# A change to a kernel

A Trainium2 kernel in raw Bass. Each change is traced through the code before it is run; then its result is given, and at the end why.

## The inputs

From the reference program:

~~~python
D_MODEL = 1024
BATCH = 1
SEQ = 1024
DEPTH = 1
ATTN_HEADS = 8
ATTN_KV_HEADS = 2
ATTN_HEAD_DIM = 64
WINDOW = 128
ATTN_BLOCK = 128
ROPE_THETA = 10000.0
DN_HEADS = 4
DN_HEAD_DIM = 128
DN_CONV = 4
DN_CHUNK = 64
ATTN_Q = ATTN_HEADS * ATTN_HEAD_DIM
ATTN_KV = ATTN_KV_HEADS * ATTN_HEAD_DIM
DN_DIM = DN_HEADS * DN_HEAD_DIM
MIX_WIDTH = ATTN_Q + DN_DIM
SPLITS = (ATTN_Q, ATTN_KV, ATTN_KV, DN_DIM, DN_DIM, DN_DIM, DN_HEADS, DN_HEADS, DN_DIM)
IN_WIDTH = ATTN_Q + 2 * ATTN_KV + 4 * DN_DIM + 2 * DN_HEADS
PEER_HEADS = 8
PEER_N_KEYS = 128
PEER_N_EXPERTS = PEER_N_KEYS * PEER_N_KEYS
PEER_QUERY_DIM = 256
PEER_TOPK = 16
PEER_TOKEN_BLOCK = 128
DEEPNORM_ALPHA = (2.0 * DEPTH) ** 0.25
DEEPNORM_BETA = (8.0 * DEPTH) ** -0.25
LN_EPS = 1e-5
RMS_EPS = 1e-6
L2_EPS = 1e-6
NEG_INF = -1e30
kernel_name = 'hymba_swa_sink_gdn_peer_deepnorm'
_drawn_inputs = setup_inputs
def setup_inputs(seed: int = 0) -> dict:
    key = jax.random.key(seed)
    ks = jax.random.split(key, 20)
    f32 = jnp.float32
    nrm = lambda k, shape, std: jax.random.normal(k, shape, f32) * std
    x = nrm(ks[0], (BATCH, SEQ, D_MODEL), 1.0)
    positions = jnp.broadcast_to(jnp.arange(SEQ, dtype=jnp.int32)[None, :], (BATCH, SEQ))
    w_in = nrm(ks[1], (D_MODEL, IN_WIDTH), D_MODEL ** -0.5)
    attn_sinks = nrm(ks[2], (ATTN_HEADS,), 0.5)
    conv_w = nrm(ks[3], (DN_CONV, 3 * DN_DIM), DN_CONV ** -0.5)
    a_log = jnp.log(jax.random.uniform(ks[4], (DN_HEADS,), f32, 1.0, 16.0))
    dt = jnp.exp(jax.random.uniform(ks[5], (DN_HEADS,), f32, math.log(1e-3), math.log(1e-1)))
    dt_bias = dt + jnp.log(-jnp.expm1(-dt))
    dn_norm_g = 1.0 + nrm(ks[6], (DN_HEAD_DIM,), 0.02)
    w_out = nrm(ks[7], (MIX_WIDTH, D_MODEL), MIX_WIDTH ** -0.5 * DEEPNORM_BETA)
    ln1_g = 1.0 + nrm(ks[8], (D_MODEL,), 0.02)
    ln1_b = nrm(ks[9], (D_MODEL,), 0.02)
    peer_w_query = nrm(ks[10], (D_MODEL, PEER_HEADS * PEER_QUERY_DIM), D_MODEL ** -0.5)
    peer_sub_keys = nrm(ks[11], (PEER_HEADS, 2, PEER_N_KEYS, PEER_QUERY_DIM // 2), (PEER_QUERY_DIM // 2) ** -0.5)
    peer_u = nrm(ks[12], (PEER_N_EXPERTS, D_MODEL), D_MODEL ** -0.5)
    peer_v = nrm(ks[13], (PEER_N_EXPERTS, D_MODEL), DEEPNORM_BETA)
    ln2_g = 1.0 + nrm(ks[14], (D_MODEL,), 0.02)
    ln2_b = nrm(ks[15], (D_MODEL,), 0.02)
    return {'x': x, 'positions': positions, 'w_in': w_in, 'attn_sinks': attn_sinks,
            'conv_w': conv_w, 'a_log': a_log, 'dt_bias': dt_bias, 'dn_norm_g': dn_norm_g,
            'w_out': w_out, 'ln1_g': ln1_g, 'ln1_b': ln1_b, 'peer_w_query': peer_w_query,
            'peer_sub_keys': peer_sub_keys, 'peer_u': peer_u, 'peer_v': peer_v,
            'ln2_g': ln2_g, 'ln2_b': ln2_b}
def setup_inputs(seed=0):
    import zlib
    import numpy as np
    out = dict(_drawn_inputs(seed))
    spreads = {}
    factors = {'attn_sinks': 8.0, 'dn_norm_g': 3.142, 'ln2_g': 2.875, 'ln2_b': 2.865}
    for name, (base, spread) in spreads.items():
        noise = np.random.default_rng([zlib.crc32(name.encode()), seed]).standard_normal(out[name].shape)
        drawn = base * np.exp(spread * noise) if base else spread * noise
        out[name] = __import__('jax').numpy.asarray(drawn.astype(out[name].dtype))
    for name, factor in factors.items():
        out[name] = (out[name] * factor).astype(out[name].dtype)
    return out
~~~

## The kernel

This version passes the check below. Parts that the changes do not touch are left out, as marked.

~~~python
import math
from contextlib import ExitStack
import numpy as np
import concourse.bass as bass
from concourse import mybir
from concourse.alu_op_type import AluOpType as ALU
ACT = mybir.ActivationFunctionType
AX = mybir.AxisListType
F32, I32, U32 = mybir.dt.float32, mybir.dt.int32, mybir.dt.uint32
P = 128
SEQ, D = 1024, 1024
NB = SEQ // P
KT = D // P
HEADS, KV, HD = 8, 2, 64
GROUP = HEADS // KV
HALF = HD // 2
DH, DK = 4, 128
CHUNK = 64
TAPS = 4
PH, KEYS, TOPK = 8, 128, 16
LISTS = 2 * PH
SLOTS = PH * TOPK
# ... lines 23 to 26 left out
W = 256
IN_CHUNKS = (HEADS * HD + 2 * KV * HD + 4 * DH * DK) // W
OUT_CHUNKS = D // W
Q_CHUNKS = LISTS * P // W
CHUNKS = IN_CHUNKS + OUT_CHUNKS + Q_CHUNKS
# ... lines 32 to 38 stand in the diff
EARLY = 2 + RING * 2 * D // (KT * W)
TWO_PI = (6.28125, 2029.0 / 2 ** 20, 2 * math.pi - 6.28125 - 2029.0 / 2 ** 20)
# ... lines 41 to 49 left out
def constants():
# ... lines 51 to 55 left out
    parts = {
# ... lines 57 to 62 left out
        "iota": row(np.arange(TOPK)),
        "freq": row(np.float32(10000.0) ** (-np.arange(HALF, dtype=np.float32) / np.float32(HALF))),
        "eps_ln": full(LN_EPS), "eps_rms": full(RMS_EPS), "eps_l2": full(L2_EPS),
        "ln_qscale": full(math.log(DK ** -0.5)),
# ... lines 67 to 90 stand in the diff
    def __init__(self, sem, per_block, before):
        self.sem, self.per_block, self.before = sem, per_block, before
    def at(self, n, k):
        assert k + self.before > 0
        return self.sem, n * self.per_block + (k + self.before)
def build(nc, io):
    ctx = ExitStack()
    with ctx:
        def sb(name, cols, dt=F32, parts=P):
            return ctx.enter_context(nc.sbuf_tensor(name, [parts, cols], dt))
        def sem(name):
            return ctx.enter_context(nc.semaphore(name))
        def signal(name, per_block=1, before=0):
            return Signal(sem(name), per_block, before)
        bank = [ctx.enter_context(nc.psum_tensor(f"bank{i}", [P, 512], F32)) for i in range(6)]
# ... lines 106 to 129 left out
        o_cat = sb("o_cat", D)
        oT = sb("oT", KT * P)
        xT = o_cat
        x1 = sb("x1", D)
        x_pair = sb("x_pair", 2 * D)
        gate_used = sb("gate_used", SLOTS)
        expert_used = sb("expert_used", SLOTS, U32)
# ... lines 137 to 139 left out
        gate = sb("gate", SLOTS)
# ... lines 141 to 146 left out
        def col(i, k=1):
            return small[:, i:i + k]
        def over_cols(ap, k):
            return ap.unsqueeze(2).to_broadcast([P, ap.shape[1], k])
# ... lines 151 to 155 left out
        S_LN1, S_OUT = 120, 200
        S_GM, S_GS, S_GR = 160, 168, 176
# ... lines 158 to 164 stand in the diff
        setup_steps = sem("setup_steps")
# ... lines 166 to 171 left out
        chunk_used = signal("chunk_used", CHUNKS, before=1)
        att_copied = signal("att_copied", 2)
        conv_copied = signal("conv_copied", 3)
        z_copied = signal("z_copied", 1)
# ... lines 176 to 192 left out
        norms = signal("norms", 2)
# ... lines 194 to 206 left out
        aT = signal("aT", 1)
# ... lines 208 to 228 left out
        root = signal("root", 2)
        root_out = signal("root_out", 1)
        dn_out = signal("dn_out", 1)
        o_T = signal("o_T", 2)
        o_Tc = signal("o_Tc", 2)
        residual = signal("residual", 1)
        ln1_rows = signal("ln1_rows", 2)
        ln2_rows = signal("ln2_rows", 2)
        var_ready = signal("var_ready", 1)
        var_out = signal("var_out", 1)
        x1_ready = signal("x1_ready", 1)
        x1_T = signal("x1_T", 2)
        x1_Tc = signal("x1_Tc", 2)
# ... lines 242 to 250 stand in the diff
        weighted = signal("weighted", SLOTS)
        rows_staged = signal("rows_staged", 1, before=1)
# ... lines 253 to 268 stand in the diff
        vrows = v_rows[:, :].rearrange("p (s c) -> p s c", s=2)
        ring3 = ring[:, :].rearrange("p (r c) -> p r c", r=RING)
# ... lines 271 to 285 left out
        top_v, top_p, pos_hi, pos_lo, pos_u, pos_v = top[0], top[1].bitcast(U32), top[2], top[3], top[4].bitcast(U32), top[5].bitcast(U32)
# ... lines 287 to 298 left out
        def alone(eng):
            eng.sem_inc(passed, 1)
        @block.sync
        def _(sp):
# ... lines 303 to 307 left out
            for c in range(1, CHUNKS):
                if c == IN_CHUNKS:
                    sp.dma_start(x1[:, :], io["x"][0]).then_inc(x_loaded.sem, 16)
                if c in KEPT:
                    sp.dma_start(kept_chunk(c), io["weights"][c]).then_inc(kept_in[KEPT.index(c)], 16)
                    continue
                s = STREAMED.index(c)
                if s >= EARLY:
                    sp.wait_ge(*chunk_used.at(0, STREAMED[s - EARLY] + 1))
                sp.dma_start(early_place(s), io["weights"][c]).then_inc(early_in[s % EARLY], 16)
            for i in range(2):
                sp.sem_inc(chunk_in[i].sem, chunk_in[i].per_block)
            with sp.Fori(1, NB) as n:
                sp.wait_ge(*o_T.at(n - 1, 2))
                alone(sp)
                sp.dma_start(xT[:, :], io["xT"][bass.ds(n, 1), :, :].rearrange("n p c -> (n p) c")).then_inc(xT_in.sem, 16)
                for s, c in enumerate(STREAMED):
                    if c == IN_CHUNKS + 2:
                        sp.wait_ge(*rows_staged.at(n, 0))
                        alone(sp)
                        sp.dma_start(x1[:, :], io["x"][bass.ds(n, 1), :, :].rearrange("n p c -> (n p) c")).then_inc(x_loaded.sem, 16)
                    sp.wait_ge(*chunk_used.at(n, STREAMED[s - 2] + 1 if s > 1 else 0))
                    alone(sp)
                    sp.dma_start(chunk[s % 2][:, :], io["weights"][c]).then_inc(chunk_in[s % 2].sem, 16)
            sp.wait_ge(*stored.at(NB, 0))
        def ring_free(j):
            before = j - RING if j >= RING else (SLOTS - 1 - (SLOTS - 1 - j) % RING) - SLOTS
            return before + 1
        def arrived(j):
            return 16 * (j // RING + 1)
        @block.gpsimd
# ... lines 339 to 346 stand in the diff
            def gather(j):
                alone(pool)
                pool.indirect_dma_start(
# ... lines 350 to 356 stand in the diff
            gathers(0, RING)
# ... lines 358 to 360 left out
        def _(pe):
# ... lines 362 to 378 left out
            def tokens_out(n, c, out, act, early):
# ... lines 380 to 382 left out
                mm.then_inc(chunk_used.sem, 1)
            def channels_out(n, c, outs, act, early):
# ... lines 385 to 388 left out
                mm.then_inc(chunk_used.sem, 1)
            def each_head(out, lhsT, rhs):
                for h in range(DH):
                    hs = slice(h * P, (h + 1) * P)
# ... lines 393 to 398 left out
            pe.sem_inc(chunk_used.sem, 1)
            pe.sem_inc(added.sem, RING)
            def ln_row(banks, row, done):
# ... lines 402 to 404 left out
                mm.then_inc(done.sem, 1)
            def in_chunk(n, c, early=False):
# ... lines 407 to 409 left out
                if c == 1:
                    tokens_out(n, 1, bank[5][:, W:2 * W], xTv, early)
                if c == 2:
                    if early:
                        pe.wait_ge(setup_in, setup)
# ... lines 415 to 420 stand in the diff
                        pe.wait_ge(*att_copied.at(n, 1))
                    if c == 7:
                        pe.wait_ge(*att_copied.at(n, 2))
                    channels_out(n, c, [bank[(4, 5, 3)[t]][:, (2 * i + j) * P:(2 * i + j + 1) * P] for j in range(2)], xTv, early)
# ... lines 425 to 438 stand in the diff
                mark("rope")
                mark("gates")
                mark("taps1")
                pe.wait_ge(*att_Tc.at(n, 3))
                pe.wait_ge(*z_copied.at(n, 1))
                pe.wait_ge(*conv_copied.at(n, 3))
# ... lines 445 to 534 left out
                for c in range(2):
                    rows = slice(c * CHUNK, (c + 1) * CHUNK)
# ... lines 537 to 544 left out
                    for h in range(DH):
                        hs = slice(h * P, (h + 1) * P)
                        mm = pe.matmul(bank[bk][:, hs], tile(A_KDEC)[rows, hs], tile(A_VN)[rows, hs], start=True, stop=True)
                    mm.then_inc(kv_done.sem, 1)
                    for h in range(DH):
                        hs = slice(h * P, (h + 1) * P)
# ... lines 551 to 561 left out
                for i in range(2):
                    turn_each(bank[3 + i], o_cat[:, i * 512:(i + 1) * 512]).then_inc(o_T.sem, 1)
                mark("o_T")
# ... lines 565 to 572 stand in the diff
                mark("x1_T")
                pe.wait_ge(*x1_Tc.at(n, 2))
                def query_chunks(i):
# ... lines 576 to 581 stand in the diff
                    pe.wait_ge(*queries_c.at(n, i + 1))
# ... lines 583 to 597 left out
                mark("sel0")
                score_keys(2)
                mark("rest0")
# ... lines 601 to 606 stand in the diff
                        in_chunk(n + 1, c)
                    mark(name)
                for name in AFTER_IN:
                    mark(name)
            def experts(n, last):
                for q in range(taken[0], last):
                    if q == 0:
                        pe.wait_ge(*sums_read.at(n, 0))
                    for j in (2 * q, 2 * q + 1):
                        pe.wait_ge(*gathered[j % RING].at(n, arrived(j)))
                    pe.wait_ge(*diag_ready.at(n, 2 * q + 2))
                    for i in range(2):
                        for c in range(2):
                            j = 2 * q + c
                            mm = pe.matmul(expert_sum[i][c * SPAN:(c + 1) * SPAN, :],
                                           diag[:, (j % DIAGS) * SPAN:(j % DIAGS + 1) * SPAN],
                                           ring3[:, j % RING, D + i * 512:D + (i + 1) * 512],
                                           start=(q == 0), stop=(q == PAIRS - 1), tile_position=(0, c * SPAN))
# ... lines 625 to 654 stand in the diff
            steps = [0]
            def then(n, ins):
                steps[0] += 1
                ins.then_inc(act_done.sem, 1)
                act.wait_ge(*act_done.at(n, steps[0]))
            act.sem_inc(key_scores_c.sem, 1)
            act.dma_start(positions_in, io["positions"]).then_inc(setup_in, 16)
            act.dma_start(conv_w[:, :], io["conv_w"]).then_inc(setup_in, 16)
            for dst, src in ((neg_a, "a_log"), (dt_b, "dt_bias"), (norm_g, "dn_norm_g"), (sinks, "attn_sinks")):
                act.dma_start(dst[:, :], io[src].partition_broadcast(P)).then_inc(setup_in, 16)
            act.wait_ge(setup_in, setup)
            act.activation(neg_a[:, :], neg_a[:, :], ACT.Exp).then_inc(neg_a_ready, 1)
# ... lines 667 to 669 left out
            def conv_part(n, t):
                act.wait_ge(*chunk_used.at(n, 5 + 2 * t))
                if t == 0:
                    act.wait_ge(*conv_tail.at(n, 0))
                act.copy(conv3[:, DH * t:DH * (t + 1), TAPS - 1:TAPS - 1 + P], by_head(bank[(4, 5, 3)[t]][:, :])).then_inc(conv_copied.sem, 1)
            def first_taps(n, tiles):
                for t in tiles:
                    act.wait_ge(*conv_copied.at(n, t // DH + 1))
                    act.activation(convo[:, t, :], conv3[:, t, 0:P], ACT.Copy, scale=conv_w[:, t * TAPS:t * TAPS + 1]).then_inc(tap0.sem, 1)
            def in_out(n, c):
                if c == 1:
                    act.wait_ge(*chunk_used.at(n, 2))
# ... lines 682 to 691 left out
            def mix(n, mark, onward=True):
# ... lines 693 to 742 left out
                act.activation(col(S_KD, DH), col(S_KD, DH), ACT.Exp).then_inc(kd_exp.sem, 1)
# ... lines 744 to 762 left out
                for c in range(2):
                    rows = slice(c * CHUNK, (c + 1) * CHUNK)
                    mark(("ws0", "ws1")[c])
                    act.wait_ge(*o_done.at(n, c + 1))
                    act.copy(tile(A_O)[rows, :], bank[2][rows, :]).then_inc(o_copied.sem, 1)
                    mark(("kv0", "kv1")[c])
                act.wait_ge(*o_ms.at(n, 1))
# ... lines 770 to 784 stand in the diff
                mark("x1_T")
                def queries_out(i):
                    act.wait_ge(*chunk_used.at(n, IN_CHUNKS + OUT_CHUNKS + 2 * (i + 1)))
                    act.copy(tile(A_QP + i % 2), bank[i % 2][:, :]).then_inc(queries_c.sem, 1)
# ... lines 789 to 794 stand in the diff
                queries_out(1)
                mark("top0")
                key_scores_out(1)
                mark("more0")
                queries_out(2)
# ... lines 800 to 805 stand in the diff
                mark("top1")
                for c, name in enumerate(NEXT_IN):
                    if onward:
                        in_out(n + 1, c)
# ... lines 810 to 823 stand in the diff
                    for j in pair:
                        act.activation(h_raw[:, j:j + 1], h_raw[:, j:j + 1], ACT.Copy, scale=gate_used[:, j:j + 1]).then_inc(weighted.sem, 1)
                    for j in pair:
                        act.wait_ge(*weighted.at(n, j + 1))
# ... lines 828 to 857 stand in the diff
            steps = [0]
            setup_step = setup_steps
            def then(n, ins):
                steps[0] += 1
                ins.then_inc(dve_done.sem, 1)
                dve.wait_ge(*dve_done.at(n, steps[0]))
            count = [0]
            def first(ins):
                count[0] += 1
                ins.then_inc(setup_step, 1)
                dve.wait_ge(setup_step, count[0])
            tt, ts, stt = dve.tensor_tensor, dve.tensor_scalar, dve.scalar_tensor_tensor
            dve.memset(state[:, :], 0.0).then_inc(state_new.sem, 1)
# ... lines 871 to 877 stand in the diff
            pos = small[:, 0:NB]
# ... lines 879 to 899 left out
            first(ts(neg_a[:, :], neg_a[:, :], -1.0, None, ALU.mult))
            dve.wait_ge(tables, 2)
            def refine(then, y, v, eps, t):
                then(tt(t, y, y, ALU.mult))
# ... lines 904 to 927 stand in the diff
            hot = arena[:, A_HOT * 512:(A_HOT + 2) * 512].rearrange("p (h k i) -> p h k i", h=4, k=TOPK)
            tv = top_v.rearrange("p (h k) -> p h k", h=PH)
            gt = gate[:, :].rearrange("p (h k) -> p h k", h=PH)
# ... lines 931 to 951 left out
            def conv_taps(n, k):
                for t in range(3 * DH):
                    if k == 1:
                        dve.wait_ge(*tap0.at(n, t + 1))
                    else:
# ... lines 957 to 963 stand in the diff
                then(n, ts(col(S_NX, DH), col(S_AX, DH), -1.0, None, ALU.mult))
# ... lines 965 to 973 left out
                tt(rot[:, :, 0:HALF], rtmp[0], rtmp[1], ALU.subtract).then_inc(roped.sem, 1)
                tt(rot[:, :, HALF:HD], rtmp[2], rtmp[3], ALU.add).then_inc(roped.sem, 1)
# ... lines 976 to 987 left out
                for i in range(4):
                    dve.wait_ge(*scored.at(n, i + 1))
                    stt(out=by_head(tile(A_P + i), 2), in0=by_head(bank[2 + i][:, :], 2), scalar=HD ** -0.5,
                        in1=over_heads(mask[:, :], 2), op0=ALU.mult, op1=ALU.add).then_inc(masked.sem, 1)
# ... lines 992 to 1006 left out
                then(n, dve.reciprocal(col(S_RIN, HEADS), col(S_DEN, HEADS)))
                mark("turn_p")
                dve.wait_ge(*probs_T.at(n, 4))
# ... lines 1010 to 1016 stand in the diff
                mark("norms")
                dve.wait_ge(*gc_copied.at(n, 2))
                then(n, tt(by_head(tile(A_DD)), by_head(bank[0][:, :]), over_cols(col(S_GC, DH), P), ALU.subtract))
# ... lines 1020 to 1022 left out
                tt(col(S_KD, DH), col(S_GL, DH), col(S_GC, DH), ALU.subtract).then_inc(kd_pre.sem, 1)
# ... lines 1024 to 1035 left out
                tt(by_head(tile(A_KBG)), by_head(bank[3][:, :]), over_cols(col(S_BG, DH), P), ALU.mult).then_inc(scaled.sem, 1)
                tt(by_head(tile(A_KDEC)), by_head(bank[3][:, :]), over_cols(col(S_KD, DH), P), ALU.mult).then_inc(scaled.sem, 1)
                mark("kk")
                dve.wait_ge(*aT.at(n, 1))
                tt(by_head(tile(A_NT)), by_head(bank[0][:, :]), over_heads(C["same16"], DH), ALU.mult).then_inc(nT_ready.sem, 1)
                dve.wait_ge(*nT_ready.at(n, 1))
                stt(out=by_head(tile(A_R)), in0=by_head(tile(A_NT)), scalar=-1.0, in1=over_heads(C["ident"], DH),
                    op0=ALU.mult, op1=ALU.add).then_inc(x0_ready.sem, 1)
# ... lines 1044 to 1062 left out
                for m, b in enumerate((1, 5)):
                    mark(("turn32", "turn64")[m])
                    dve.wait_ge(*merge.at(n, m + 1))
                    tt(tile(A_R), tile(A_R), bank[b][:, :], ALU.subtract).then_inc(merged.sem, 1)
# ... lines 1067 to 1069 left out
                for c in range(2):
                    rows = slice(c * CHUNK, (c + 1) * CHUNK)
                    dve.wait_ge(*solved_copied.at(n, 1))
                    dve.wait_ge(*w_state.at(n, c + 1))
                    tt(tile(A_VN)[rows, :], tile(A_U)[rows, :], bank[bw][rows, :], ALU.subtract).then_inc(v_new.sem, 1)
# ... lines 1075 to 1078 left out
                    for h in range(DH):
                        hs = slice(h * P, (h + 1) * P)
# ... lines 1081 to 1091 left out
                dve.wait_ge(*root.at(n, 1))
                refine(lambda ins: then(n, ins), col(S_RT, DH), col(S_SS, DH), RMS_EPS, col(S_RT + 4, DH))
# ... lines 1094 to 1111 stand in the diff
                    then(n, sixteen_best(n, best_v, best_i, [arena[:, A_S * 512 + l * KEYS:A_S * 512 + (l + 1) * KEYS] for l in range(4 * i, 4 * i + 4)], 4 * i,
                                         lambda: mark(f"top{i}")))
                    keys_of = slice(4 * i * TOPK, 4 * (i + 1) * TOPK)
                    dve.tensor_copy(best_if[:, keys_of], best_i[:, keys_of])
                    mark(f"more{i}")
                    pair = (2 * i, 2 * i + 1)
                    cands = [arena[:, A_CAND * 512 + h * 256:A_CAND * 512 + (h + 1) * 256] for h in pair]
                    for h, cd in zip(pair, cands):
                        ins = tt(cd.rearrange("p (a b) -> p a b", a=TOPK), bv[:, h, 0, :].unsqueeze(2).to_broadcast([P, TOPK, TOPK]),
# ... lines 1121 to 1128 stand in the diff
                    then(n, ts(pos_v[:, two], top_p[:, two], TOPK - 1, None, ALU.bitwise_and))
                    dve.tensor_copy(pos_hi[:, two], pos_u[:, two])
# ... lines 1131 to 1136 left out
                    for side, h in sides:
                        ins = tt(hot[:, 2 * side + h % 2], hot[:, 2 * side + h % 2], bi[:, h, side, :].unsqueeze(1).to_broadcast([P, TOPK, TOPK]), ALU.mult)
                    then(n, ins)
                    for side, pos_s in enumerate((pos_hi, pos_lo)):
# ... lines 1141 to 1155 stand in the diff
                for s in range(2):
# ... lines 1157 to 1171 stand in the diff
                ins.then_inc(rows_staged.sem, 1)
            def experts(n, first, last):
                if first == 0:
                    dve.wait_ge(*rows_staged.at(n, 1))
                for q in range(first, last):
                    for j in (2 * q, 2 * q + 1):
# ... lines 1178 to 1226 stand in the diff
def by_partition(a):
    return np.ascontiguousarray(a.reshape(-1, P, a.shape[1]).transpose(1, 0, 2)).reshape(P, -1)
def kernel(**inputs):
# ... lines 1230 to 1234 left out
    qkv, dn = HEADS * HD + 2 * KV * HD, DH * DK
# ... lines 1236 to 1253 left out
    io = {k: nc.dram_tensor(f"in_{k}", v.shape, mybir.dt.from_np(v.dtype), kind="ExternalInput").ap() for k, v in arrays.items()}
    io["out"] = nc.dram_tensor("out_0", (NB, P, D), F32, kind="ExternalOutput").ap()
# ... lines 1256 to 1258 left out
~~~

## The check

Each version is built for the chip and then run in the instruction-level simulator with its race detector on. The run must end, and the outputs must be finite and agree with the reference within bounds. A version can fail by a data race, a semaphore race, a deadlock, NaN or inf, wrong values, a read of memory that it has not written, or a refusal by the build. The simulator fills memory that was never written with NaN and refuses most reads of bytes that still belong to an earlier tile.

## Change 1, to the kernel above

~~~diff
--- before.py
+++ after.py
@@ -32,7 +32,7 @@
 RING = 8
 PAIRS = SLOTS // 2
 SPAN = P // 2
-STAGED = 112
+PART = SLOTS // 4
 DIAGS = 4
 KEPT = (0, 1, IN_CHUNKS, IN_CHUNKS + 1)
 STREAMED = [c for c in range(CHUNKS) if c not in KEPT]
@@ -67,24 +67,28 @@
         "halves": (i % SPAN) == np.arange(SPAN)[None, :],
     }
     return np.concatenate([np.asarray(parts[k], np.float32) for k in CONSTS], axis=1)
-STEPS = dict(
+EARLIER = dict(
     rope=1, gates=1, taps1=1, scores=2, taps2=1, softmax=1, turn_p=1, att_o=2,
-    norms=2, decay=2, kk=1, aT=1, pow2=2, pow4=2, pow8=1, prod3=1, turn32=2, merge32=1, turn64=1,
-    merge64=1, solve=2, ws0=1, kv0=2, ws1=1, kv1=1, dn=2, o_T=1, out0=2, out1=1, x1_T=1, qu0=1,
-    top0=1, more0=1, sel0=1, rest0=1, pick0=1, top1=1, more1=1, sel1=1, rest1=1, pick1=1,
-    top2=1, more2=1, sel2=1, rest2=1, pick2=1, top3=1, more3=1, sel3=1, rest3=1, pick3=1,
+    norms=2, decay=2, kk=1, aT=1, pow2=2, pow4=1, pow8=1, prod3=1, turn32=1, merge32=1, turn64=1,
+    merge64=1, solve=2, ws0=1, kv0=2, ws1=1, kv1=1, dn=2, o_T=1, out0=1, out1=1, out2=1, out3=1,
+    scale1=1, shift1=1, x1_T=1, half_q=1, qu0=1, top0=1, more0=1, sel0=1, rest0=1, pick0=1,
 )
 NEXT_IN = ("more1", "sel1", "rest1", "pick1", "top2", "more2", "sel2", "rest2", "pick2", "top3", "more3")
 AFTER_IN = ("sel3", "rest3", "pick3")
-assert 2 * sum(STEPS.values()) >= STAGED + RING
+OWN = {name: 1 for name in ("top1",) + NEXT_IN + AFTER_IN}
+assert sum(EARLIER.values()) + sum(OWN.values()) == PAIRS and 2 * sum(OWN.values()) <= PART
 class Marks:
-    def __init__(self, pairs=None, behind={}):
-        self.names, self.pairs, self.behind, self.done = list(STEPS), pairs, behind, 0
+    def __init__(self, earlier=None, own=None, behind={}):
+        self.names, self.behind = list(EARLIER) + list(OWN), behind
+        self.earlier, self.own, self.done = earlier, own, sum(OWN.values())
     def __call__(self, name):
         assert self.names.pop(0) == name
-        if self.pairs:
-            self.pairs(self.done, self.done + STEPS[name])
-            self.done += STEPS[name]
+        if name == "top1":
+            self.done = 0
+        pairs, count = (self.own, OWN[name]) if name in OWN else (self.earlier, EARLIER[name])
+        if pairs:
+            pairs(self.done, self.done + count)
+        self.done += count
         if name in self.behind:
             self.behind[name]()
 class Signal:
@@ -158,7 +162,6 @@
         S_RT = 184
         setup_in = sem("setup_in")
         late_in = sem("late_in")
-        first_staged = sem("first_staged")
         kept_in = [sem(f"kept_in{i}") for i in range(len(KEPT))]
         early_in = [sem(f"early_in{i}") for i in range(EARLY)]
         passed = sem("passed")
@@ -242,9 +245,10 @@
         queries_c = signal("queries_c", 4)
         key_scores = signal("key_scores", 4)
         key_scores_c = signal("key_scores_c", 4, before=1)
-        best_sub = signal("best_sub", 1)
-        best_exp = signal("best_exp", 1)
-        chosen = signal("chosen", 2, before=1)
+        best_sub = signal("best_sub", 2)
+        best_exp = signal("best_exp", 2)
+        gates_out = signal("gates_out", 2)
+        late_gates = signal("late_gates", 1)
         gathered = [signal(f"gathered{i}", 16 * len(range(i, SLOTS, RING))) for i in range(RING)]
         dotted = signal("dotted", SLOTS)
         gelued = signal("gelued", PAIRS)
@@ -253,16 +257,16 @@
         diag_ready = signal("diag_ready", SLOTS)
         added = signal("added", SLOTS, before=RING)
         sums_read = signal("sums_read", 1, before=1)
-        out_ready = signal("out_ready", 1, before=2)
-        staged = signal("staged", 2)
+        out_ready = signal("out_ready", 1, before=1)
+        staged = signal("staged", 4)
         stored = signal("stored", 16, before=32)
-        DVE_STEPS, ACT_STEPS, LN_STEPS = 91, 6, 7
+        DVE_STEPS, ACT_STEPS, LN_STEPS = 94, 6, 7
         dve_done = signal("dve_done", DVE_STEPS)
         act_done = signal("act_done", ACT_STEPS)
         dve_out_done = signal("dve_out_done", LN_STEPS)
         act_out_done = signal("act_out_done", 1)
         LN1_G, LN1_B = (bank[0], bank[1]), (bank[5], bank[2])
-        LN2_G, LN2_B = (bank[4], bank[5]), (bank[2], bank[3])
+        LN2_G, LN2_B = (bank[0], bank[1]), (bank[2], bank[4])
         conv3 = conv_in[:, :].rearrange("p (t c) -> p t c", t=3 * DH)
         convo = conv[:, :].rearrange("p (t c) -> p t c", t=3 * DH)
         keysT = k_keys[0:HD, :].rearrange("p (g c) -> p g c", g=KV)
@@ -339,8 +343,8 @@
         def _(pool):
             def gathers(n, first=0):
                 for j in range(first, SLOTS):
-                    if j in (first, STAGED):
-                        pool.wait_ge(*staged.at(n, 1 + (j == STAGED)))
+                    if j % PART == 0:
+                        pool.wait_ge(*staged.at(n, 1 + j // PART))
                         alone(pool)
                     pool.wait_ge(*added.at(n, ring_free(j)))
                     gather(j)
@@ -350,7 +354,7 @@
                     out=ring[:, (j % RING) * 2 * D:(j % RING + 1) * 2 * D], out_offset=None, in_=io["uv"],
                     in_offset=bass.IndirectOffsetOnAxis(ap=expert_used[:, j:j + 1], axis=0),
                 ).then_inc(gathered[j % RING].sem, 16)
-            pool.wait_ge(first_staged, 1)
+            pool.wait_ge(*staged.at(0, 1))
             for j in range(RING):
                 pool.wait_ge(*chunk_used.at(0, 1 + max(c for s, c in enumerate(STREAMED) if s % EARLY == 2 + j)))
                 gather(j)
@@ -415,6 +419,8 @@
                     for k in range(KT):
                         pe.matmul(bank[3][:, W:W + 2 * DH], xTv[:, k, :], ba[:, k, :], start=(k == 0), stop=(k == KT - 1))
                     tokens_out(n, 2, bank[3][:, 0:W], xTv, early)
+                if c == 3 and not early:
+                    pe.wait_ge(*out_ready.at(n - 1, 0))
                 if 3 <= c < 9:
                     t, i = (c - 3) // 2, (c - 3) % 2
                     if c == 5:
@@ -425,14 +431,12 @@
                 if c >= 9:
                     pe.wait_ge(*conv_copied.at(n, 1))
                     tokens_out(n, c, bank[4][:, (c - 9) * W:(c - 8) * W], xTv, early)
-            def mix(n, mark, early=False, onward=True):
+            def mix(n, mark, turn_over, early=False, onward=True):
                 pe.wait_ge(*roped.at(n, 2))
                 alone(pe)
                 for h in range(HEADS):
                     mm = pe.transpose(bank[h // 4][0:HD, (h % 4) * P:(h % 4 + 1) * P], rot[:, h, :], ident)
                 mm.then_inc(att_T.sem, 1)
-                pe.wait_ge(*out_ready.at(n, -1))
-                alone(pe)
                 for g in range(KV):
                     mm = pe.transpose(bank[2][0:HD, g * P:(g + 1) * P], rot[:, HEADS + g, :], ident)
                 mm.then_inc(att_T.sem, 1)
@@ -565,8 +569,9 @@
                 pe.wait_ge(*o_Tc.at(n, 2))
                 for c in range(OUT_CHUNKS):
                     tokens_out(n, IN_CHUNKS + c, bank[3 + c // 2][:, (c % 2) * W:(c % 2 + 1) * W], oTv, early)
-                    if c % 2:
-                        mark(f"out{c // 2}")
+                    mark(f"out{c}")
+                mark("scale1")
+                mark("shift1")
                 pe.wait_ge(*x1_ready.at(n, 1))
                 for i in range(2):
                     turn_each(bank[3 + i], x1[:, i * 512:(i + 1) * 512]).then_inc(x1_T.sem, 1)
@@ -576,6 +581,8 @@
                     if i >= 2:
                         pe.wait_ge(*queries_c.at(n, i - 1))
                     for c in (2 * i, 2 * i + 1):
+                        if c == 1:
+                            mark("half_q")
                         b = bank[i % 2]
                         channels_out(n, IN_CHUNKS + OUT_CHUNKS + c, [b[:, (2 * (c % 2) + j) * P:(2 * (c % 2) + j + 1) * P] for j in range(2)], oTv, early)
                 def score_keys(i):
@@ -601,6 +608,7 @@
                 query_chunks(3)
                 mark("pick0")
                 score_keys(3)
+                turn_over(n)
                 mark("top1")
                 for c, name in enumerate(NEXT_IN):
                     if onward:
@@ -625,30 +633,25 @@
                             if i == 1:
                                 mm.then_inc(added.sem, 1)
                 taken[0] = last
-            def second_norm_rows(n, onward):
+            def second_norm_rows(n):
                 pe.wait_ge(*key_scores_c.at(n, 4))
-                if onward:
-                    pe.wait_ge(*conv_copied.at(n + 1, 3))
-                    pe.wait_ge(*z_copied.at(n + 1, 1))
                 ln_row(LN2_G, 2, ln2_rows)
                 ln_row(LN2_B, 3, ln2_rows)
+            def turn_over(n):
+                experts(n - 1, PAIRS)
+                second_norm_rows(n)
+                taken[0] = 0
             taken = [0]
             for c in range(IN_CHUNKS):
                 in_chunk(0, c, early=True)
-            mix(0, Marks(), early=True)
+            mix(0, Marks(own=lambda a, b: experts(0, b - 1)), lambda n: None, early=True)
+            after_own = taken[0]
             with pe.Fori(1, NB - 1) as n:
-                taken[0] = 0
-                mix(n, Marks(lambda a, b: experts(n - 1, b - 1)))
-                second_norm_rows(n, True)
-                experts(n - 1, PAIRS)
-            taken[0] = 0
-            mix(NB - 1, Marks(lambda a, b: experts(NB - 2, b - 1)), onward=False)
-            second_norm_rows(NB - 1, False)
-            experts(NB - 2, PAIRS)
-            taken[0] = 0
-            experts(NB - 1, RING)
-            pe.wait_ge(*out_ready.at(NB - 2, 1))
-            second_norm_rows(NB - 1, False)
+                mix(n, Marks(lambda a, b: experts(n - 1, b - 1), lambda a, b: experts(n, b - 1)), turn_over)
+                assert taken[0] == after_own
+            mix(NB - 1, Marks(lambda a, b: experts(NB - 2, b - 1), lambda a, b: experts(NB - 1, b - 1)), turn_over, onward=False)
+            pe.wait_ge(*out_ready.at(NB - 1, 0))
+            second_norm_rows(NB - 1)
             experts(NB - 1, PAIRS)
         @block.scalar
         def _(act):
@@ -770,15 +773,18 @@
                 then(n, act.activation(col(S_RT, DH), col(S_SS, DH), ACT.Ln, bias=C["eps_rms"]))
                 act.activation(col(S_RT, DH), col(S_RT, DH), ACT.Exp, scale=-0.5).then_inc(root.sem, 1)
                 mark("dn")
+                act.wait_ge(*stored.at(n, -16))
                 for i in range(2):
                     act.wait_ge(*o_T.at(n, i + 1))
                     act.copy(oT[:, i * 512:(i + 1) * 512], bank[3 + i][:, :]).then_inc(o_Tc.sem, 1)
                 mark("o_T")
-                mark("out0")
+                for c in range(OUT_CHUNKS):
+                    mark(f"out{c}")
                 act.wait_ge(*var_ready.at(n, 1))
                 then(n, act.activation(col(S_LN1), col(S_LN1 + 3), ACT.Ln, bias=C["eps_ln"]))
                 act.activation(col(S_LN1), col(S_LN1), ACT.Exp, scale=-0.5).then_inc(root.sem, 1)
-                mark("out1")
+                mark("scale1")
+                mark("shift1")
                 for i in range(2):
                     act.wait_ge(*x1_T.at(n, i + 1))
                     act.copy(oT[:, i * 512:(i + 1) * 512], bank[3 + i][:, :]).then_inc(x1_Tc.sem, 1)
@@ -789,6 +795,10 @@
                 def key_scores_out(i):
                     act.wait_ge(*key_scores.at(n, i + 1))
                     act.copy(tile(A_S + i), bank[2][:, :]).then_inc(key_scores_c.sem, 1)
+                def exponents(part, heads):
+                    act.wait_ge(*best_sub.at(n, part))
+                    act.activation(gate[:, heads], gate[:, heads], ACT.Exp).then_inc(best_exp.sem, 1)
+                mark("half_q")
                 queries_out(0)
                 key_scores_out(0)
                 mark("qu0")
@@ -800,6 +810,7 @@
                 mark("sel0")
                 key_scores_out(2)
                 mark("rest0")
+                exponents(1, slice(0, PART))
                 queries_out(3)
                 mark("pick0")
                 key_scores_out(3)
@@ -810,14 +821,15 @@
                     mark(name)
                 for name in AFTER_IN[:-1]:
                     mark(name)
-                act.wait_ge(*best_sub.at(n, 1))
-                act.activation(gate[:, :], gate[:, :], ACT.Exp).then_inc(best_exp.sem, 1)
+                exponents(2, slice(PART, SLOTS))
                 mark("pick3")
             def experts(n, first, last):
                 if first == 0:
                     act.wait_ge(*rows_staged.at(n, 1))
                 for q in range(first, last):
                     pair = (2 * q, 2 * q + 1)
+                    if pair[0] == PART:
+                        act.wait_ge(*late_gates.at(n, 1))
                     act.wait_ge(*dotted.at(n, 2 * q + 2))
                     act.activation(h_raw[:, pair[0]:pair[1] + 1], h_raw[:, pair[0]:pair[1] + 1], ACT.Gelu).then_inc(gelued.sem, 1)
                     act.wait_ge(*gelued.at(n, q + 1))
@@ -828,30 +840,29 @@
                         act.wait_ge(*added.at(n, j - DIAGS + 1))
                         act.activation(diag[:, (j % DIAGS) * SPAN:(j % DIAGS + 1) * SPAN], C["halves"], ACT.Copy,
                                        scale=h_raw[:, j:j + 1]).then_inc(diag_ready.sem, 1)
-            def finish(n):
+            def second_root(n):
                 act.wait_ge(*var_out.at(n, 1))
                 act.activation(col(S_OUT), col(S_OUT + 3), ACT.Ln, bias=C["eps_ln"]).then_inc(act_out_done.sem, 1)
                 act.wait_ge(*act_out_done.at(n, 1))
                 act.activation(col(S_OUT), col(S_OUT), ACT.Exp, scale=-0.5).then_inc(root_out.sem, 1)
+            def store(n):
                 act.wait_ge(*out_ready.at(n, 1))
-                act.dma_start(io["out"][bass.ds(n, 1), :, :].rearrange("n p c -> (n p) c"), o_cat[:, :]).then_inc(stored.sem, 16)
+                act.dma_start(io["out"][bass.ds(n, 1), :, :].rearrange("n p c -> (n p) c"), oT[:, :]).then_inc(stored.sem, 16)
+            def marks(n):
+                return Marks(lambda a, b: experts(n - 1, a, b), lambda a, b: experts(n, a, b),
+                             {"top1": lambda: second_root(n - 1), "pick1": lambda: store(n - 1)})
             def late_loads():
                 act.dma_start(sub_keys[:, :], io["sub_keys"]).then_inc(late_in, 16)
                 act.dma_start(k_keys[LN_ROWS, :], io["ln_rows"]).then_inc(late_in, 16)
             for c in range(IN_CHUNKS):
                 in_out(0, c)
-            mix(0, Marks(behind={"gates": late_loads}))
+            mix(0, Marks(own=lambda a, b: experts(0, a, b), behind={"gates": late_loads}))
             with act.Fori(1, NB - 1) as n:
-                marks = Marks(lambda a, b: experts(n - 1, a, b))
-                mix(n, marks)
-                experts(n - 1, marks.done, PAIRS)
-                finish(n - 1)
-            marks = Marks(lambda a, b: experts(NB - 2, a, b))
-            mix(NB - 1, marks, onward=False)
-            experts(NB - 2, marks.done, PAIRS)
-            finish(NB - 2)
-            experts(NB - 1, 0, PAIRS)
-            finish(NB - 1)
+                mix(n, marks(n))
+            mix(NB - 1, marks(NB - 1), onward=False)
+            experts(NB - 1, sum(OWN.values()), PAIRS)
+            second_root(NB - 1)
+            store(NB - 1)
             assert steps[0] == ACT_STEPS, steps
         @block.vector
         def _(dve):
@@ -871,7 +882,7 @@
             dve.memset(k_keys[0:HD, :], 0.0)
             dve.memset(v_rows[:, :], 0.0).then_inc(att_kept.sem, 1)
             dve.memset(conv_in[:, :], 0.0).then_inc(conv_tail.sem, 1)
-            for unused in (rows_staged, sums_read, chosen, out_ready):
+            for unused in (rows_staged, sums_read, out_ready):
                 dve.sem_inc(unused.sem, unused.before)
             dve.wait_ge(setup_in, setup)
             first(dve.memset(mask[:, 0:P], NEG))
@@ -904,24 +915,26 @@
                 then(stt(out=t, in0=v, scalar=eps, in1=t, op0=ALU.add, op1=ALU.mult))
                 then(ts(t, t, -0.5, 1.5, ALU.mult, ALU.add))
                 then(tt(y, y, t, ALU.mult))
-            def layer_norm(then, x, g, b, g_there, b_there, out, at, var, rooted):
+            halves = [slice(i * 512, (i + 1) * 512) for i in range(2)]
+            def norm_stats(then, x, at, var):
                 bn = small[:, at + 4:at + 16].rearrange("p (a c) -> p a c", a=2)
-                for i in range(2):
-                    ins = dve.bn_stats(bn[:, i, :], x[:, i * 512:(i + 1) * 512])
+                for i, half in enumerate(halves):
+                    ins = dve.bn_stats(bn[:, i, :], x[:, half])
                 then(ins)
                 alone(dve)
                 dve.bn_aggr(col(at + 2, 2), small[:, at + 4:at + 16]).then_inc(var.sem, 1)
+            def norm_scale(then, x, g, g_there, at, rooted):
                 dve.wait_ge(*rooted)
                 refine(then, col(at), col(at + 3), LN_EPS, col(at + 1))
                 then(ts(x[:, :], x[:, :], col(at + 2), col(at), ALU.subtract, ALU.mult))
-                halves = [slice(i * 512, (i + 1) * 512) for i in range(2)]
                 dve.wait_ge(*g_there)
                 for i, half in enumerate(halves):
                     ins = tt(x[:, half], x[:, half], g[i][:, :], ALU.mult)
                 then(ins)
+            def norm_shift(x, b, b_there):
                 dve.wait_ge(*b_there)
                 for i, half in enumerate(halves):
-                    ins = tt(out[:, half], x[:, half], b[i][:, :], ALU.add)
+                    ins = tt(x[:, half], x[:, half], b[i][:, :], ALU.add)
                 return ins
             bv = best_v.rearrange("p (h s k) -> p h s k", s=2, k=TOPK)
             bi = best_if.rearrange("p (h s k) -> p h s k", s=2, k=TOPK)
@@ -957,7 +970,7 @@
                         dve.wait_ge(*conv_step.at(n, (k - 2) * 3 * DH + t + 1))
                     stt(out=convo[:, t, :], in0=conv3[:, t, k:k + P], scalar=conv_w[:, t * TAPS + k:t * TAPS + k + 1],
                         in1=convo[:, t, :], op0=ALU.mult, op1=ALU.add).then_inc(conv_step.sem, 1)
-            def mix(n, mark):
+            def mix(n, mark, turn_over):
                 steps[0] = 0
                 dve.wait_ge(*att_copied.at(n, 2))
                 then(n, tt(col(S_AX, DH), att[:, 772:776], dt_b[:, :], ALU.add))
@@ -1010,7 +1023,6 @@
                 dve.wait_ge(*g_ready.at(n, 1))
                 tt(by_head(tile(A_UG)), over_heads(C["upto"], DH), over_cols(col(S_G, DH), P), ALU.mult).then_inc(g_ready.sem, 1)
                 dve.wait_ge(*att_o.at(n, 1))
-                dve.wait_ge(*stored.at(n, -16))
                 tt(o_cat[:, 0:512].rearrange("p (h c) -> p h c", h=HEADS), bank[4][:, :].rearrange("p (h c) -> p h c", h=HEADS),
                    over_cols(col(S_RIN, HEADS), HD), ALU.mult).then_inc(att_out.sem, 1)
                 mark("att_o")
@@ -1094,18 +1106,25 @@
                 tt(by_head(o_cat[:, 512:1024]), by_head(tile(A_O)), over_cols(col(S_RT, DH), P), ALU.mult).then_inc(dn_out.sem, 1)
                 mark("dn")
                 mark("o_T")
+                mark("out0")
+                mark("out1")
                 dve.wait_ge(*x_loaded.at(n, 16))
                 for i in range(2):
                     dve.wait_ge(*chunk_used.at(n, IN_CHUNKS + 2 * (i + 1)))
                     ins = stt(out=x1[:, i * 512:(i + 1) * 512], in0=x1[:, i * 512:(i + 1) * 512], scalar=ALPHA,
                               in1=bank[3 + i][:, :], op0=ALU.mult, op1=ALU.add)
                     if i == 0:
-                        mark("out0")
+                        mark("out2")
                 ins.then_inc(residual.sem, 1)
                 dve.wait_ge(*residual.at(n, 1))
-                layer_norm(lambda ins: then(n, ins), x1, LN1_G, LN1_B, ln1_rows.at(n, 1), ln1_rows.at(n, 2), x1, S_LN1, var_ready, root.at(n, 2)).then_inc(x1_ready.sem, 1)
-                mark("out1")
+                norm_stats(lambda ins: then(n, ins), x1, S_LN1, var_ready)
+                mark("out3")
+                norm_scale(lambda ins: then(n, ins), x1, LN1_G, ln1_rows.at(n, 1), S_LN1, root.at(n, 2))
+                mark("scale1")
+                norm_shift(x1, LN1_B, ln1_rows.at(n, 2)).then_inc(x1_ready.sem, 1)
+                mark("shift1")
                 mark("x1_T")
+                mark("half_q")
                 mark("qu0")
                 for i in range(4):
                     dve.wait_ge(*key_scores_c.at(n, i + 1))
@@ -1121,8 +1140,9 @@
                                  bv[:, h, 1, :].unsqueeze(1).to_broadcast([P, TOPK, TOPK]), ALU.add)
                     then(n, ins)
                     then(n, sixteen_best(n, top_v, top_p, cands, 2 * i, lambda: mark(f"sel{i}")))
-                    if i == 3:
-                        tt(gt, tv, tv[:, :, 0:1].to_broadcast([P, PH, TOPK]), ALU.subtract).then_inc(best_sub.sem, 1)
+                    if i in (0, 3):
+                        hs = slice(0, 2) if i == 0 else slice(2, PH)
+                        tt(gt[:, hs], tv[:, hs], tv[:, hs, 0:1].to_broadcast([P, hs.stop - hs.start, TOPK]), ALU.subtract).then_inc(best_sub.sem, 1)
                     mark(f"rest{i}")
                     two = slice(2 * i * TOPK, 2 * (i + 1) * TOPK)
                     ts(pos_u[:, two], top_p[:, two], 4, None, ALU.logical_shift_right)
@@ -1141,15 +1161,20 @@
                         ins = dve.tensor_reduce(pos_s[:, two], hot[:, 2 * side:2 * side + 2].rearrange("p h k i -> p (h k) i"), AX.X, ALU.add)
                     then(n, ins)
                     ins = stt(out=pos_hi[:, two], in0=pos_hi[:, two], scalar=float(KEYS), in1=pos_lo[:, two], op0=ALU.mult, op1=ALU.add)
-                    if i < 3:
-                        then(n, ins)
-                        mark(f"pick{i}")
-                ins.then_inc(chosen.sem, 1)
-                dve.wait_ge(*best_exp.at(n, 1))
-                then(n, dve.tensor_reduce(col(S_GS, PH), gt, AX.X, ALU.add))
-                then(n, dve.reciprocal(col(S_GR, PH), col(S_GS, PH)))
-                tt(gt, gt, over_cols(col(S_GR, PH), TOPK), ALU.mult).then_inc(chosen.sem, 1)
-                mark("pick3")
+                    then(n, ins)
+                    by_pair(expert_used, pos_hi, i * PART, (i + 1) * PART).then_inc(staged.sem, 1)
+                    mark(f"pick{i}")
+                    if i == 0:
+                        weights_out(n, 1, slice(0, 2))
+                        turn_over(n)
+                weights_out(n, 2, slice(2, PH))
+                by_pair(gate_used, gate, PART, SLOTS).then_inc(late_gates.sem, 1)
+            def weights_out(n, part, hs):
+                dve.wait_ge(*best_exp.at(n, part))
+                then(n, dve.tensor_reduce(col(S_GS + hs.start, hs.stop - hs.start), gt[:, hs], AX.X, ALU.add))
+                then(n, dve.reciprocal(col(S_GR + hs.start, hs.stop - hs.start), col(S_GS + hs.start, hs.stop - hs.start)))
+                tt(gt[:, hs], gt[:, hs], over_cols(col(S_GR + hs.start, hs.stop - hs.start), TOPK), ALU.mult).then_inc(gates_out.sem, 1)
+                dve.wait_ge(*gates_out.at(n, part))
             def by_pair(dst, src, first, last):
                 to = dst[:, first:last].rearrange("p (m c) -> p m c", c=2)
                 of = src[:, first:last].rearrange("p (m s) -> p m s", s=2)
@@ -1157,15 +1182,8 @@
                     for c in range(2):
                         ins = dve.tensor_copy(to[s * SPAN:(s + 1) * SPAN, :, c], of[c * SPAN:(c + 1) * SPAN, :, s])
                 return ins
-            def stage_first_ring():
-                by_pair(expert_used, pos_hi, 0, RING).then_inc(first_staged, 1)
-            def stage_experts(n, part, start=0):
-                s = (start, STAGED) if part == 0 else (STAGED, SLOTS)
-                dve.wait_ge(*chosen.at(n, 1))
-                by_pair(expert_used, pos_hi, *s).then_inc(staged.sem, 1)
             def stage_rows(n):
-                dve.wait_ge(*chosen.at(n, 2))
-                by_pair(gate_used, gate, 0, SLOTS)
+                by_pair(gate_used, gate, 0, PART)
                 for s in range(2):
                     for c in range(2):
                         ins = dve.tensor_copy(x_pair[s * SPAN:(s + 1) * SPAN, c * D:(c + 1) * D], x1[c * SPAN:(c + 1) * SPAN, :])
@@ -1178,49 +1196,48 @@
                         dve.wait_ge(*gathered[j % RING].at(n, arrived(j)))
                         u = ring3[:, j % RING, 0:D]
                         dve.tensor_tensor_reduce(u, u, x_pair[:, (j % 2) * D:(j % 2 + 1) * D], 1.0, 0.0, ALU.mult, ALU.add, h_raw[:, j:j + 1]).then_inc(dotted.sem, 1)
-            def finish(n, onward):
-                done = [0]
-                def then_out(ins):
-                    done[0] += 1
+            out_steps = [0]
+            def then_out(n):
+                def wait_for(ins):
+                    out_steps[0] += 1
                     ins.then_inc(dve_out_done.sem, 1)
-                    dve.wait_ge(*dve_out_done.at(n, done[0]))
+                    dve.wait_ge(*dve_out_done.at(n, out_steps[0]))
+                return wait_for
+            def read_sums(n):
                 dve.wait_ge(*added.at(n, SLOTS))
-                x_out = x_pair[:, 0:D]
                 for i in range(2):
                     for c in range(2):
                         rows = slice(c * SPAN, (c + 1) * SPAN)
-                        ins = stt(out=x_out[rows, i * 512:(i + 1) * 512], in0=x_pair[rows, c * D + i * 512:c * D + (i + 1) * 512],
+                        ins = stt(out=oT[rows, i * 512:(i + 1) * 512], in0=x_pair[rows, c * D + i * 512:c * D + (i + 1) * 512],
                                   scalar=ALPHA, in1=expert_sum[i][rows, :], op0=ALU.mult, op1=ALU.add)
                 ins.then_inc(sums_read.sem, 1)
+            def second_stats(n):
+                out_steps[0] = 0
                 dve.wait_ge(*sums_read.at(n, 1))
-                dve.wait_ge(*stored.at(n, 0))
-                if onward:
-                    dve.wait_ge(*chunk_used.at(n + 2, IN_CHUNKS))
-                layer_norm(then_out, x_out, LN2_G, LN2_B, ln2_rows.at(n, 1), ln2_rows.at(n, 2), o_cat, S_OUT, var_out, root_out.at(n, 1)).then_inc(out_ready.sem, 1)
-                dve.wait_ge(*out_ready.at(n, 1))
-                assert done[0] == LN_STEPS, done
-            mix(0, Marks(behind={"pick0": stage_first_ring}))
+                norm_stats(then_out(n), oT, S_OUT, var_out)
+            def second_scale(n):
+                norm_scale(then_out(n), oT, LN2_G, ln2_rows.at(n, 1), S_OUT, root_out.at(n, 1))
+                assert out_steps[0] == LN_STEPS, out_steps
+            def second_shift(n):
+                norm_shift(oT, LN2_B, ln2_rows.at(n, 2)).then_inc(out_ready.sem, 1)
+            def turn_over(n):
+                dve.wait_ge(*chunk_used.at(n, CHUNKS))
+                read_sums(n - 1)
+                stage_rows(n)
+            def marks(n):
+                return Marks(lambda a, b: experts(n - 1, a, b), lambda a, b: experts(n, a, b),
+                             {"top1": lambda: second_stats(n - 1), "more1": lambda: second_scale(n - 1),
+                              "sel1": lambda: second_shift(n - 1)})
+            mix(0, Marks(own=lambda a, b: experts(0, a, b)), stage_rows)
             assert steps[0] == DVE_STEPS, steps
-            stage_experts(0, 0, RING)
-            stage_experts(0, 1)
-            stage_rows(0)
             with dve.Fori(1, NB - 1) as n:
-                marks = Marks(lambda a, b: experts(n - 1, a, b))
-                mix(n, marks)
-                stage_experts(n, 0)
-                experts(n - 1, marks.done, PAIRS)
-                stage_experts(n, 1)
-                finish(n - 1, True)
-                stage_rows(n)
-            marks = Marks(lambda a, b: experts(NB - 2, a, b))
-            mix(NB - 1, marks)
-            stage_experts(NB - 1, 0)
-            experts(NB - 2, marks.done, PAIRS)
-            stage_experts(NB - 1, 1)
-            finish(NB - 2, False)
-            stage_rows(NB - 1)
-            experts(NB - 1, 0, PAIRS)
-            finish(NB - 1, False)
+                mix(n, marks(n), turn_over)
+            mix(NB - 1, marks(NB - 1), turn_over)
+            experts(NB - 1, sum(OWN.values()), PAIRS)
+            read_sums(NB - 1)
+            second_stats(NB - 1)
+            second_scale(NB - 1)
+            second_shift(NB - 1)
 def chunked(w):
     d, m = w.shape
     return np.ascontiguousarray(w.reshape(d // P, P, m // W, W).transpose(2, 1, 0, 3)).reshape(m // W, P, -1)
~~~

### Trace

1. Hunks in order.
   - `STAGED` goes and `PART` = 32 arrives. `STEPS` becomes `EARLIER` and `OWN`, and `Marks` takes two pair callbacks.
   - `first_staged` is dropped. `best_sub`, `best_exp` and `gates_out` count 2 per block, `late_gates` 1, `staged` 4, and `out_ready` has before=1. `DVE_STEPS` is 94, and LN2 banks are 0, 1, 2, 4.
   - Pool waits on `staged` every 32 slots.
   - PE: the `out_ready` wait moves to in-chunk 3. `turn_over` finishes block n-1's experts and writes the LN2 rows. The tail changes.
   - ACT: `stored.at(n, -16)` now guards `oT`. `exponents` splits in two, `finish` becomes `second_root` and `store`, and the store reads `oT`.
   - DVE: `layer_norm` splits in three, gates are computed in two parts, and `expert_used` is staged per part. `read_sums` writes `oT`. The waits `stored.at(n, -16)`, `stored.at(n, 0)`, `chunk_used.at(n + 2, IN_CHUNKS)` and `out_ready.at(n, 1)` leave DVE.

2. Pair counts. `EARLIER`: rope to att_o 10, norms to turn64 14 (24), merge64 to out3 15 (39), scale1 to pick0 10 (49). `OWN`: 1+11+3 = 15. The total of 64 equals `PAIRS`, and 30 <= 32. The assert holds.

3. Step counts. The extra `then(n, ins)` for i=3 adds 1, and two `weights_out` calls of 2 steps replace one group of 2, adding 2: 91+3 = 94. Second norm: stats 1, refine 4, scale 1, gain 1 = 7 = `LN_STEPS`. Both match.

4. Does PE's `taken` stay consistent? mix(0) ends its own marks at b-1 = 14. The loop starts at 14 with q=14, pick0 reaches 63, `turn_over` does q=63 and resets to 0, and the own marks end at 14. The assert `taken[0] == after_own` holds.

5. LN2 banks. Before `second_norm_rows(n)`, banks 0 and 1 were read by `queries_c` copies that `score_keys(3)` waits for. Bank 2 is covered by `key_scores_c.at(n, 4)` and bank 4 by `x1_Tc.at(n, 2)`. DVE waits `ln2_rows.at(n-1, 1)`; for n=1 that is 1, given by block 1's first row. The next PE writer of bank 4 is in-chunk 3 of n+1, with `out_ready.at(n, 0)` = n+1, met by the initial 1 plus shifts 0..n-1. Banks 0, 1, 2 follow later in PE order. In the tail, `out_ready.at(7, 0)` = 8 = 1+7. Closed.

6. Can PE at in-chunk 3 deadlock with DVE's shift? DVE reaches sel1 after own pair 2, whose slots 4 and 5 need no freed ring slot of this block. Its scale needs `root_out`, which ACT gives at top1 after pair 0. ACT's pair 2 needs two slots added, which PE gives at more1. ACT's `store(n-1)` stands behind pick1, after the shift. No cycle.

7. Gathers. `staged` value 4n+1 releases slots 0..31, and DVE needs only slots up to 29 in its own marks. `expert_used` columns of part i are rewritten one block later. Their gathers have been waited for by DVE, since pair 62 is consumed before part 0's write and pair 63 at pick0. No overlap.

8. Gates. ACT exponentiates columns 0:32 after `best_sub` 2n+1 and the rest after 2n+2. `weights_out` waits `best_exp` and `gates_out`. `gate_used` 0:32 is rewritten after `added.at(n-1, SLOTS)`, which follows every ACT reader. The later columns are guarded by `late_gates.at(n, 1)` at pair 16. Pair 15 is block n+1's rope pair and pair 16 its gates pair, so no wait is stuck.

9. `x_pair`: `read_sums(n-1)` reads it, then `stage_rows(n)` overwrites it with no wait on the same engine. DVE is a strict in-order queue. The Trainium skill describes stale reads for read-after-write, not a write overtaking an earlier instruction's read. A residual doubt, not a finding.

10. `o_cat` is also `xT`. With the norm output gone from it, block n's attention write comes after `att_o.at(n, 1)`, a PE increment behind all in-chunks of n, and matmuls complete in order. The `xT` load waits `o_T.at(n - 1, 2)`. Ordered.

11. `oT` in a middle block, n=3. `store(1)` was issued in block 2 behind pick1. ACT's `act.wait_ge(*stored.at(n, -16))` in block 3 is 3*16+16 = 64. `sp` ends on `stored.at(NB, 0)` = 160 = 32+8*16, so the start value is 32, and 64 means stores 0 and 1 have landed. Then ACT writes `oT`, PE reads it, and DVE waits `chunk_used.at(n, CHUNKS)` before `read_sums(2)` writes it. The loop body is ordered through ACT's wait.

12. `oT` in the tail. In block 7 the wait is 7*16+16 = 128 = 32+6*16, covering stores 0..5. `store(6)` is issued later in that block, at pick1: `act.dma_start(... oT[:, :]).then_inc(stored.sem, 16)`. No block 8 exists, so no further `stored.at(n, -16)` runs. DVE then executes `experts(NB - 1, sum(OWN.values()), PAIRS)` and `read_sums(NB - 1)`, whose `stt(out=oT[rows, ...])` writes the bytes `store(6)` reads.

13. Does anything order DVE behind that DMA's completion? `read_sums` waits only `dve.wait_ge(*added.at(n, SLOTS))`. That chain runs through PE and ACT's `diag_ready`. ACT issued the DMA before those activations, but issuing is not completing: the Trainium skill's DMA page makes the completion semaphore the ordering a kernel author has. `stored` at 144 is waited for by no engine before this write. `sp` waits for 160 only at the end and signals nobody. The gathers are other DMAs, which imply nothing about this one. The old `dve.wait_ge(*stored.at(n, 0))` is gone, as is the old separation of `x_out` from the stored buffer. The read of `oT` by `store(6)` and the write by `read_sums(7)` are unordered.

14. Remaining tail: `second_stats` waits `sums_read` 9, ACT's root follows `var_out`, and `store(7)` waits `out_ready.at(7, 1)` = 9. These fit the counts.

15. Weighing. Counts, banks and cross-engine waits close elsewhere; the same-engine `x_pair` overwrite is a weak doubt. The missing order in the tail exists on every schedule, although some 49 pairs of work normally give the DMA time to finish, so values would probably be right. A detector that goes by order rather than timing should report DVE's write to `oT` against the DMA read of `store(6)`. The forecast is a data race.

Verdict before the run: it fails with a data race (chance of passing: 14 in 100).

### Result

The version failed with a data race.

~~~text
RaceCondition: Single-core race (core 0)
WRITE(x_pair) without proper synchronization with prior op READ(x_pair) which is DVE instruction #814, but this WRITE is only synchronized with DVE instructions through #813.
Prior Instruction I-9836 : DVE TensorScalarPtr wait:S[added]>=R[DVE_tmp_9833] out=[dt.float32@oT_set:[[1024, 64], [1, 512]]] in=[dt.float32@x_pair_set:[[2048, 64], [1, 512]], 1.189207115002721, dt.float32@expert_sum0_set:[[512, 64], [1, 512]]] op0=AluOpType.mult reverse0=False op1=AluOpType.add reverse1=False apply_transpose=False is_tensor_scalar_addr=False is_scalar_tensor_tensor=True is_tensor_tensor_scan=False negate_second_output=False 
Current Instruction I-9844 : DVE TensorCopy out=[dt.float32@x_pair_set:[[2048, 64], [1, 1024]]] in=[dt.float32@x1_set:[[1024, 64], [1, 1024]]] 
~~~

## Trying a fix

The message pairs DVE read #814 (I-9836) with a later DVE write of `x_pair` (I-9844), ordered only through #813. I-9836 waits on `added` and reads `expert_sum0`: the first `stt` of `read_sums(n - 1)`. I-9844 copies `x1` into `x_pair`, in `stage_rows(n)`. The new `turn_over` calls them back to back. Step 9 saw this pair but trusted queue order, which proves no completion. The old `finish` waited for `sums_read` first; that wait now stands in `second_stats`, too late. The last `stt` increments `sums_read`, so waiting for it before staging covers all four reads, and the first block needs none. The separate tail fault of steps 12 and 13 also needs a cure: `read_sums(NB - 1)` must wait until `store(6)` has landed, at 7*16+32 = 144.

~~~diff
--- before.py
+++ after.py
@@ -1224,4 +1224,5 @@
                 dve.wait_ge(*chunk_used.at(n, CHUNKS))
                 read_sums(n - 1)
+                dve.wait_ge(*sums_read.at(n - 1, 1))
                 stage_rows(n)
             def marks(n):
@@ -1235,4 +1236,5 @@
             mix(NB - 1, marks(NB - 1), turn_over)
             experts(NB - 1, sum(OWN.values()), PAIRS)
+            dve.wait_ge(*stored.at(NB - 1, 0))
             read_sums(NB - 1)
             second_stats(NB - 1)
~~~

`sums_read.at(n - 1, 1)` is n+1: the initial 1 plus n calls of `read_sums`, the last just issued, so the wait cannot stick. The tail wait for 144 counts stores 0 to 6, and ACT issues `store(6)` at pick1 without needing the tail of DVE; `store(7)` follows that wait. No step count changes. The remaining risk is a hidden third fault, since the detector stopped at its first finding, perhaps in buffers that left-out lines alias. Chance of passing: 79 in 100.

The patched version passed the check.

The run confirms the two waits together; neither was tested alone, and the patched version was not run on a chip. The patch cures the reported fault by placing the completion wait between the reads and the overwrite. It gives up the overlap of those instructions, and of `store(6)` with the last `read_sums`. In the loop the later `sums_read` wait in `second_stats` is now redundant; the tail still needs it.

## Why change 1 failed

The rule comes from the message: a DVE overwrite, from another buffer, of bytes that an earlier DVE computation reads needs an observed completion. In the kernel before the change, `finish` held `dve.wait_ge(*sums_read.at(n, 1))` ahead of its norm, and `stage_rows` came after `finish`.

On a chip, likely only the checker objects (not run). The Trainium skill's PSUM page calls the ScalarE and VectorE queues strict FIFO, and its VectorE page says that one intervening DVE operation removed even the stale read-after-write it measured. Four copies into `gate_used` stand here.

The trace in hindsight. Right outcome by a wrong cause: steps 12 and 13 decided it with the tail `oT` race. Step 9 named the real pair and set it aside. False there: "A residual doubt, not a finding"; it is the reported race. False in step 15: "the same-engine `x_pair` overwrite is a weak doubt"; it is met already in the `Fori` body, before the tail. The counts recompute: 64 pairs, 94 steps, `stored` 64, 128, 144 and 160, `sums_read` 9. The failing run never reached the `oT` fault; the patched version closes it with `dve.wait_ge(*stored.at(NB - 1, 0))`, 144, all of stores 0 to 6. That the failing version would be refused for it is likely, not run. The start value 32 of `stored` is likely: its increments stand in left-out lines.

To carry over. When a routine is split and its self-wait moves to a later part, list every buffer the first part reads and check that no same-engine write to it now comes before the wait; when such a write on DVE comes from another buffer, as here, this checker demands a wait or an explicit drain even on an in-order queue.
